# A change to a kernel

A Trainium2 kernel in Tile. Each change is traced through the code before it is run; then its result is given, and at the end why.

## The inputs

From the reference program:

~~~python
D_MODEL = 1024
BATCH = 1
SEQ = 256
DEPTH = 2
N_MIXERS = 2
N_POOL_GROUPS = 4
POOL_GROUP = D_MODEL // N_POOL_GROUPS
POOL_WINDOWS = (2, 4, 8, 16)
N_HEADS = 16
QK_NOPE = 64
QK_ROPE = 32
V_HEAD = 64
Q_LORA = D_MODEL // 4
KV_LORA = D_MODEL // 8
ROPE_THETA = 10000.0
D_FF = 11 * D_MODEL // 4
Q_BLOCK = 128
EPS = 1e-6
N_MOD = 9
N_POOL_LAYERS = (DEPTH + 1) // 2
N_MLA_LAYERS = DEPTH // 2
ATTN_SCALE = (QK_NOPE + QK_ROPE) ** -0.5
DEPTH_2 = 1
N_HEADS_A = 8
N_KV_HEADS_A = 2
HEAD_DIM_A = 64
IDX_HEADS = 8
IDX_DIM = 64
TOPK_MAX = 256
CONV_CH = 512
CONV_WIDTH = 31
N_MEM = 256
MEM_HEADS = 4
MEM_HEAD_DIM = 128
N_BRANCHES = 3
N_GROUPS = 4
EXPERTS_PER_GROUP = 8
N_EXPERTS = N_GROUPS * EXPERTS_PER_GROUP
TOP_K_INNER = 2
D_FF_EXPERT = 256
IN_COLS = sum(SPLIT_SIZES)
_drawn_inputs = setup_inputs
def setup_inputs(seed=0):
    out = dict(first_inputs(seed))
    for name, value in second_inputs(seed + 1).items():
        if name != "x":
            out[name + "_2"] = value
    return out
def setup_inputs(seed=0):
    import zlib
    import numpy as np
    out = dict(_drawn_inputs(seed))
    spreads = {}
    factors = {'pool_b': 2.883,
     'mla_q_norm': 4.269,
     'g_mix_2': 3.305,
     'b_gate_2': 8.0,
     'g_qa_2': 8.0,
     'g_ka_2': 8.0,
     'g_idx_k_2': 5.437,
     'conv_b_2': 8.0,
     'ln_g_2': 15.05,
     'ln_b_2': 37.712,
     'g_mem_2': 8.0,
     'g_qm_2': 8.0,
     'g_km_2': 8.0,
     'b_rg_2': 64.0,
     'b_re_2': 58.167,
     'g_ffn_2': 7.681}
    for name, (base, spread) in spreads.items():
        noise = np.random.default_rng([zlib.crc32(name.encode()), seed]).standard_normal(out[name].shape)
        drawn = base * np.exp(spread * noise) if base else spread * noise
        out[name] = __import__('jax').numpy.asarray(drawn.astype(out[name].dtype))
    for name, factor in factors.items():
        out[name] = (out[name] * factor).astype(out[name].dtype)
    return out
~~~

## The kernel

This version passes the check below. Parts that the changes do not touch are left out, as marked.

~~~python
from contextlib import ExitStack, contextmanager
import numpy as np
import concourse.bacc as bacc
import concourse.bass as bass
import concourse.tile as tile
from concourse import mybir
from concourse.bass_utils import run_bass_kernel_spmd
F32 = mybir.dt.float32
F32R = mybir.dt.float32r
AF = mybir.ActivationFunctionType
OP = mybir.AluOpType
AX = mybir.AxisListType
PSUM = bass.MemoryType.PSUM
S = 256
D = 1024
# ... lines 16 to 18 left out
N_EXP = 32
SLOTS = 64
# ... lines 21 to 26 left out
WARM = 2, 2, 4, 2
MAN = {mybir.EngineType.PE, mybir.EngineType.SP}
UNIT = 1024
# ... lines 30 to 97 left out
def pool_window():
# ... lines 99 to 101 left out
    for g, w in enumerate(WINDOWS):
        lo, hi = np.clip(t - w // 2, 0, S), np.clip(t + w // 2, 0, S)
# ... lines 104 to 187 left out
def col_array(a):
    out = []
    for name, w in COLS:
        out.append(np.reshape(a[name], (w, 128)).T)
# ... lines 192 to 194 left out
CONSTS = [("ident", 128), ("o1024", 128), ("ones", 128), ("mhalf", 32), ("o512", 128),
          ("rope32", 64), ("rope64", 128), ("causal", 512), ("half", 2), ("quarter", 4),
          ("before", 128), ("fold", 128), ("iota", 64), ("iota8", 8), ("slot", 1)]
BIG = 3e38
GONE = -3.3e38
NEG = -1e30
# ... lines 201 to 211 left out
def const_array():
# ... lines 213 to 215 left out
    causal = np.where(q[None, :] <= q[:, None], BIG, -BIG).astype(np.float32)
    rows = lambda v: np.broadcast_to(np.asarray(v, np.float32).reshape(1, -1), (128, np.size(v)))
    c = {
        "ident": np.eye(128, dtype=np.float32),
# ... lines 220 to 227 left out
        "causal": causal.reshape(2, 128, S).transpose(1, 0, 2).reshape(128, 512),
# ... lines 229 to 232 left out
        "quarter": (i[:, None] // 32 == np.arange(4)),
    }
    return np.ascontiguousarray(np.concatenate([c[n] for n, _ in CONSTS], 1).astype(np.float32))
class Feed:
    def __init__(self, b, stream, blocks, raw_bufs, unit_bufs):
# ... lines 238 to 245 stand in the diff
        self.taken = []
        self.slot_of = {}
        self.left = [len(blk) for blk in blocks]
        self.loaded = 0
        for _ in range(min(self.R, len(blocks))):
            self.load()
    def load(self):
        i = self.loaded
        if i < len(self.blocks):
            n = len(self.blocks[i]) * UNIT
# ... lines 256 to 261 left out
    def src(self, k):
        i, q, _ = self.units[k]
        assert i < self.loaded
        return self.raw[i % self.R][:, q * UNIT:(q + 1) * UNIT]
    def can(self):
# ... lines 267 to 270 left out
        return i < self.loaded and (not needs_place(u) or bool(self.open))
# ... lines 272 to 277 left out
    def start_now(self):
        k = self.started
        u = self.units[k][2]
        if needs_place(u):
            s = self.slot_of[k] = self.open.pop(0)
            if u[0] != "mem":
                self.nc.scalar.copy(self.hi[s], self.src(k))
        self.started += 1
    def end_now(self):
# ... lines 287 to 290 left out
        elif u[0] == "mem":
            self.b.mem_unit(k, self.src(k))
        elif needs_place(u):
            s = self.slot_of[k]
            self.nc.vector.tensor_sub(self.lo[s], self.src(k), self.hi[s].bitcast(F32))
# ... lines 296 to 307 left out
    def until(self, u):
        k = self.place[u]
# ... lines 310 to 314 left out
    def place(self):
# ... lines 316 to 318 left out
    def take(self, u, hold=False):
        k = self.until(u)
        s = self.slot_of[k]
        if not hold:
            self.taken.append(s)
        return self.hi[s], self.lo[s]
    def free(self, n=1):
        self.open += self.taken[:n]
        del self.taken[:n]
    def whole(self, u):
        k = self.until(u)
# ... lines 330 to 342 stand in the diff
COMMON = ("sqa", "sq", "sqh", "z", "diag", "ry", "gc", "shc", "scc", "rc", "rce")
class Build:
    def __init__(self, tc, ins, keep, psum):
        self.tc, self.nc, self.ins, self.keep = tc, tc.nc, ins, keep
        banks = [psum.tile([128, 512], F32, name=f"bank{i}") for i in range(8)]
        self.F, self.Y = banks[:4], banks[4:]
        self.co, ncol = col_offsets()
        self.cols = keep.tile([128, ncol], F32, name="cols")
        self.ko, ncon = const_offsets()
        self.last = self.ko["before"]
        self.con = keep.tile([128, self.last], F32, name="con")
# ... lines 354 to 357 left out
        self.rows = keep.tile([128, nrow], F32, name="rows")
        self.x = keep.tile([128, KT, S], F32, name="x")
        self.early = self.ko["mhalf"] + 32
        self.gate = []
        self.rings = {}
    pt_bufs = rope_bufs = 2
    share = False
    def first_loads(self, pool):
        nc, c, n = self.nc, self.ins["c"], self.early
        self.mod = [pool.tile([128, 72], F32, name=f"mod{l}") for l in range(2)]
        self.sc = pool.tile([128, D], F32, name="sc")
        nc.scalar.dma_start(self.sc, bass.AP(tensor=c.tensor, offset=c.offset, ap=[[0, 128], [1, D]]))
# ... lines 370 to 373 left out
        nc.scalar.activation(self.sc, self.sc, AF.Silu)
# ... lines 375 to 381 left out
    def streams(self, pool):
        self.stream = lambda name, dtype: pool.tile([128, KT, 258], dtype, name=name, tag=name)
        self.hh, self.hl = self.stream("hh", F32R), self.stream("hl", F32R)
        self.r = pool.tile([128, S], F32, name="r")
        for h in (self.hh, self.hl):
# ... lines 387 to 393 left out
    def const(self, name):
        o, n = self.ko[name], dict(CONSTS)[name]
        if o >= self.last:
            return self.con2[:, o - self.last:o - self.last + n]
        return self.con[:, o:o + n]
    @contextmanager
    def behind(self):
        with ExitStack() as st:
            for i in self.gate:
# ... lines 403 to 405 left out
    def phase(self, name):
        old = self.tmp
        with self.tc.tile_pool(name=name, bufs=1) as self.tmp:
            yield
        self.tmp = old
    def t(self, name, shape, dtype=F32, bufs=2, tag=None):
        if name in self.rings:
            self.rings[name].append(self.rings[name].pop(0))
            return self.rings[name][-1]
        pool = self.base if name in COMMON else self.tmp
        kw = {} if tag is None else {"tag": tag}
        return pool.tile([128] + list(shape), dtype, name=name, bufs=bufs, **kw)
    def ada_unit(self, u, raw):
        _, l, t = u
        self.nc.vector.scalar_tensor_tensor(raw, raw, 1.0, self.sc, op0=OP.mult, op1=OP.mult,
                                            accum_out=self.mod[l][:, t:t + 1])
# ... lines 422 to 457 left out
    def spread_cols(self, rc, bank, out=None):
        nc = self.nc
        d = self.t("diag", [2, 128], bufs=1)
        nc.vector.tensor_scalar(d[:, 0], self.const("ident"), rc[:, 0:1], None, op0=OP.mult)
# ... lines 462 to 466 left out
    def squares(self, pairs, added=3):
# ... lines 468 to 482 left out
    def mm3(self, out, w, x, start, stop):
        nc = self.nc
        for i, (a, b) in enumerate(((w[0], x[0]), (w[1], x[0]), (w[0], x[1]))):
            nc.tensor.matmul(out, a, b, start=start and i == 0, stop=stop and i == 2,
                             skip_group_check=True)
    def split(self, hi, lo, src):
        self.nc.scalar.copy(hi, src)
        self.nc.vector.tensor_sub(lo, src, hi.bitcast(F32))
    def split_scaled(self, hi, lo, src, scale):
        a = self.nc.scalar.activation(hi, src, AF.Copy, scale=scale)
        return a, self.nc.vector.scalar_tensor_tensor(lo, src, scale, hi.bitcast(F32), op0=OP.mult, op1=OP.subtract)
    def pair(self, name, shape, src, bufs=2):
        hi, lo = self.t(name + "h", shape, F32R, bufs), self.t(name + "l", shape, F32R, bufs)
        self.split(hi, lo, src)
        return hi, lo
# ... lines 498 to 501 left out
    def normal(self, k, sh, sca):
        nc = self.nc
        z = self.t("z", [S], bufs=self.rope_bufs)
        hi, lo = self.h_at(k)
# ... lines 506 to 508 left out
        nc.scalar.activation(hi, z, AF.Identity, bias=sh[:, k:k + 1])
# ... lines 510 to 520 left out
    def post(self, y2, g, sca, fill=(), gated=True):
        nc = self.nc
        self.gate = []
        fill = fill or (lambda: self.warm(WARM[0], self.F[3]), lambda: self.warm(WARM[1], self.F[2]))
# ... lines 525 to 533 left out
        def lo_part(k):
            hi, lo = self.h_at(k)
# ... lines 536 to 558 left out
    def ffn(self, l, s, pre=None):
        nc, f, F, Y = self.nc, self.feed, self.F, self.Y
        w, act = {}, {}
        def bank(j):
# ... lines 563 to 665 left out
    def pool(self):
        nc, f, F, Y = self.nc, self.feed, self.F, self.Y
        tok = [slice(0, 128), slice(128, 256)]
        A, G = (F[0], F[1]), ((F[2], F[3]), (Y[0], Y[1]))
        pw = [f.take(("pw", q)) for q in range(2)]
        at = lambda ps, g: ps[g // 2][:, (g % 2) * S:(g % 2 + 1) * S]
        for kt in range(KT):
# ... lines 673 to 679 left out
        for q in range(2):
            nc.scalar.copy(sw[:, q], A[q])
        rc = self.rstd_cols(self.squares(self.xs), Y[2], "o1024")
        gs = [(self.t(f"ps{t}h", [2, 512], F32R, 1), self.t(f"ps{t}l", [2, 512], F32R, 1)) for t in range(2)]
        for q in range(2):
            for t in range(2):
                v = self.t("pg", [512], bufs=2)
                nc.vector.scalar_tensor_tensor(v, G[t][q], rc[:, t:t + 1], sw[:, q], op0=OP.mult, op1=OP.add)
                self.split(gs[t][0][:, q], gs[t][1][:, q], v)
# ... lines 689 to 694 left out
        for g in range(4):
            ps = (Y[3], F[0], F[1], Y[2])[g]
            for d in range(2):
                for t in range(2):
                    for i in range(2):
                        c = (g % 2) * S + d * 128
                        nc.tensor.matmul(ps[:, d * S:(d + 1) * S], gs[t][i][:, g // 2, c:c + 128],
                                         pm[t][:, g * S:(g + 1) * S], start=d == 0 and t == 0 and i == 0,
                                         stop=t == 1 and i == 1, skip_group_check=True)
# ... lines 704 to 706 left out
            for d in range(2):
                k = 2 * g + d
                nc.scalar.activation(y[:, k], m[:, d], AF.Identity, bias=bs[:, k:k + 1],
                                     scale=self.col("pool_scale", k))
        f.free(2)
        return y
    def transposed(self, out, src):
        self.nc.tensor.transpose(out, src, self.const("ident"))
    def rope(self, out, src, table, t, heads, half):
        nc = self.nc
        tab = self.const(table).rearrange("p (c t h) -> p c t h", c=2, t=2)
# ... lines 718 to 720 left out
        for c, (u, v), op in ((0, (x1, x2), OP.subtract), (1, (x2, x1), OP.add)):
# ... lines 722 to 726 left out
    def softmax(self, src, scale=None, cols=None):
        nc = self.nc
        mx, nb, sm, rs = (self.t("sm" + c, [2], bufs=3) for c in "mbsr")
        nc.vector.tensor_reduce(mx, src, axis=AX.X, op=OP.max)
        p = self.t("smp", [2, S], bufs=self.pt_bufs)
        if cols is None:
            nc.vector.tensor_scalar(nb, mx, -scale, None, op0=OP.mult)
        else:
            nc.vector.scalar_tensor_tensor(nb, mx, -1.0, cols, op0=OP.mult, op1=OP.mult)
        for b in range(2):
            nc.scalar.activation(p[:, b], src[:, b], AF.Exp, bias=nb[:, b:b + 1],
                                 scale=scale if cols is None else cols[:, b:b + 1], accum_out=sm[:, b:b + 1])
        nc.vector.reciprocal(rs, sm)
        nc.vector.tensor_scalar(p[:, 0], p[:, 0], rs[:, 0:1], None, op0=OP.mult)
        if self.share:
            nc.scalar.activation(p[:, 1], p[:, 1], AF.Copy, scale=rs[:, 1:2])
        else:
            nc.vector.tensor_scalar(p[:, 1], p[:, 1], rs[:, 1:2], None, op0=OP.mult)
        return p
    def by_key(self, p, bank):
        pt = bank.rearrange("p (a b) -> p a b", a=2)
# ... lines 748 to 754 stand in the diff
    def mla_shift(self):
        def piece(n):
            for q in (2 * n, 2 * n + 1):
                w = self.feed.take(("li", q), True)
                for k in (2 * q, 2 * q + 1):
                    c = slice((k % 2) * 416, (k % 2 + 1) * 416)
                    self.mm3(self.F[0][:, :416], self.shift_at(k), (w[0][:, c], w[1][:, c]), k == 0, k == KT - 1)
        return lambda: piece(0), lambda: piece(1)
    def mla(self):
        nc, f, F, Y = self.nc, self.feed, self.F, self.Y
        tok = [slice(0, 128), slice(128, 256)]
        parts = self.squares(self.xs, 2)
        for k in range(KT):
            w = f.held(("li", k // 2))
            rhs = tuple(p[:, (k % 2) * 416:(k % 2 + 1) * 416] for p in w)
            for out, x in ((F[1], self.h_at(k, tok[0])), (F[2], self.h_at(k, tok[1]))):
                self.mm3(out[:, :416], x, rhs, k == 0, k == KT - 1)
# ... lines 772 to 775 left out
        two = lambda name, shape: tuple(self.t(name + c, shape, F32R, 1) for c in "hl")
        cqT, kvT, krT = two("cqT", [2, S]), two("kvT", [S]), self.t("krT", [S], F32R, 1)
# ... lines 778 to 780 left out
        nc.scalar.copy(sw, F[0][:, :416])
        for c in (slice(0, 256), slice(256, 416)):
            for t in range(2):
                nc.vector.scalar_tensor_tensor(lat[:, t, c], F[1 + t][:, c], rc[:, t:t + 1], sw[:, c],
                                               op0=OP.mult, op1=OP.add)
# ... lines 786 to 788 left out
        for c in range(2):
            self.split_scaled(cqT[0][:, c], cqT[1][:, c], Y[0][:, c * S:(c + 1) * S], self.col("mla_q_norm", c))
        ss = self.t("lss", [2, 2], bufs=1)
        jk = self.t("ljk", [S], bufs=1)
        for i, (c, n) in enumerate(((slice(256, 384), 128), (slice(0, 256), 256))):
            for t in range(2):
                nc.scalar.activation(jk[:, :n], lat[:, t, c], AF.Square, scale=float(n) ** -0.5,
# ... lines 796 to 799 left out
        for t in range(2):
            for k in range(2):
                c = slice(k * 512, (k + 1) * 512)
                self.mm3(Y[2 + t], (cqT[0][:, k, tok[t]], cqT[1][:, k, tok[t]]), (w[0][:, c], w[1][:, c]),
# ... lines 804 to 810 left out
        for t in range(2):
# ... lines 812 to 815 left out
            self.split(k2[:, t, :, 0], k2[:, t, :, 1], twice)
        for t in range(2):
            self.transposed(Y[1][:, tok[t]], kv[:, t])
        self.split(*kvT, Y[1][:, :S])
# ... lines 820 to 857 left out
    def attend_stages(self, kv, cqT, kvT, krT, qr, rq):
        b, nc, f = self, self.nc, self.feed
        F, Y = self.F, self.Y
# ... lines 861 to 864 left out
        qn, ql, q2, qt, p, pt = {}, {}, {}, {}, {}, {}
        of = lambda w, h: tuple(a[:, (h % 8) * 128:(h % 8 + 1) * 128] for a in w[h // 8])
        class Stages:
# ... lines 868 to 893 left out
            def scores(self, h):
                ps, q = S2[h % 2], ql[h // 2]
                for t in range(2):
                    out = ps[:, t * S:(t + 1) * S]
                    b.mm3(out, (q[0][:, h % 2, tok[t]], q[1][:, h % 2, tok[t]]), kvT, t == 0, False)
                    nc.tensor.matmul(out, qt[h // 2][:, h % 2, tok[t]], krT, start=False, stop=True,
                                     skip_group_check=True)
# ... lines 901 to 933 left out
    def whole_tile(self, ps, unit, x, start=True):
        w, done = self.feed.whole(unit)
        for k in range(KT):
            self.nc.tensor.matmul(ps, w[:, k * 128:(k + 1) * 128], x[:, k], start=start and k == 0, stop=k == KT - 1,
                                  skip_group_check=True)
        done()
    def feature_tile(self, ps, unit, x):
        w = self.feed.take(unit)
        for k in range(KT):
            c = slice(k * 128, (k + 1) * 128)
            self.mm3(ps, (w[0][:, c], w[1][:, c]), x[k], k == 0, k == KT - 1)
        self.feed.free()
    def mem_unit(self, k, src):
        nc, u = self.nc, self.feed.units[k][2]
        s = self.feed.slot_of[k]
        hi, lo = self.feed.hi[s], self.feed.lo[s]
        for i in range(4):
            c = slice(i * S, (i + 1) * S)
            self.split_scaled(hi[:, c], lo[:, c], src[:, c], self.col("g_mem_2", 4 * u[1] + i))
        src = src.rearrange("p (k t) -> p k t", k=4)
        for i in (0, 2):
            first = u[1] == 0 and i == 0
            sq = self.memsq if first else self.msq
            nc.scalar.activation(sq, src[:, i:i + 2], AF.Square)
            if not first:
                nc.vector.tensor_add(self.memsq, self.memsq, sq)
    def mem_products(self, name, banks):
        f = self.feed
        m = [f.take(("mem", q), True) for q in range(2)]
        at = lambda k, t: tuple(p[:, (k % 4) * S + t * 128:(k % 4) * S + (t + 1) * 128] for p in m[k // 4])
        def part(q):
            w = f.take((name, q))
            for i in range(2):
                k = 2 * q + i
                c = slice(i * 512, (i + 1) * 512)
                for t in range(2):
                    self.mm3(banks[t], at(k, t), (w[0][:, c], w[1][:, c]), k == 0, k == KT - 1)
# ... lines 971 to 973 left out
    def tokens(self, banks, name, units, n, per, between=None):
        f = self.feed
        for q in range(units):
            w = f.take((name, q))
            for i in range(min(per, KT - per * q)):
                k = per * q + i
                c = slice(i * n, (i + 1) * n)
                for t in range(2):
                    self.mm3(banks[t][:, :n], self.h_at(k, slice(t * 128, (t + 1) * 128)), (w[0][:, c], w[1][:, c]),
# ... lines 983 to 987 left out
    def head_scale(self, src, heads, dim, name):
        nc = self.nc
        ss = self.t(name + "s", [2, heads], bufs=1)
        for t in range(2):
            sq = self.t("smp", [2, S], bufs=self.pt_bufs).rearrange("p a b -> p (a b)")[:, :heads * dim]
            nc.scalar.activation(sq, src[:, t], AF.Square, scale=float(dim) ** -0.5)
            nc.vector.tensor_reduce(ss[:, t], sq.rearrange("p (h d) -> p h d", h=heads), axis=AX.X, op=OP.add)
        r = self.rsqrt(ss.rearrange("p a b -> p (a b)"), 2 * heads, name)
        return r.rearrange("p (a b) -> p a b", a=2)
    def turn_tiles(self, dst, src, banks):
        for q in range(2):
# ... lines 999 to 1002 left out
            self.split(dst[0][:, 2 * q:2 * q + 2].rearrange("p a b -> p (a b)"),
                       dst[1][:, 2 * q:2 * q + 2].rearrange("p a b -> p (a b)"), banks[q])
    def mixer(self, rc, rcm):
        nc, f, F, Y = self.nc, self.feed, self.F, self.Y
        tok = [slice(0, 128), slice(128, 256)]
        two = lambda name, shape, tag=None: tuple(
            self.base.tile([128] + shape, F32R, name=name + c, bufs=1, tag=(tag or name) + c) for c in "hl")
        wide = lambda name, tag: self.base.tile([128, KT * S], F32, name=name, bufs=1, tag=tag)
# ... lines 1011 to 1033 stand in the diff
                self.whole_tile(ps, ("gt", k), xn)
            else:
                self.feature_tile(ps, ("gt", k), xp)
            nc.scalar.activation(self.gates[:, k % 8], ps, AF.Tanh, scale=0.5, bias=hb[:, k:k + 1])
        def gated(dst, q):
            g = self.gates[:, 2 * q:2 * q + 2]
            nc.vector.scalar_tensor_tensor(dst.rearrange("p a b -> p (a b)"), g.rearrange("p a b -> p (a b)"), 1.0,
                                           self.Y[q], op0=OP.add, op1=OP.mult)
        with self.phase("early"):
            kr, qm = halves(wide("tok0", "M"))
            qis, qir = halves(wide("tok1", "G"))
# ... lines 1045 to 1051 stand in the diff
            self.tokens((F[0], F[1]), "qi", 4, 512, 2, lambda q: q == 0 and self.spread_cols(rc, Y[3], self.r))
            rk = self.head_scale(kr, 4, 128, "mkr")
            for t in range(2):
                for h in range(4):
                    c = slice(h * 128, (h + 1) * 128)
                    nc.vector.scalar_tensor_tensor(kr[:, t, c], kr[:, t, c], rk[:, t, h:h + 1], self.row("g_km_2"),
                                                   op0=OP.mult, op1=OP.mult)
            for t in range(2):
                nc.scalar.activation(qis[:, t], F[t], AF.Copy, scale=rc[:, t:t + 1])
            self.indexer_keys(kvs)
# ... lines 1062 to 1065 left out
            for t in range(2):
                nc.scalar.activation(qm[:, t], F[2 + t], AF.Copy, scale=rc[:, t:t + 1])
# ... lines 1068 to 1074 left out
            kq = self.attention_keys(kvs, vp)
            self.tokens((Y[2], Y[3]), "qa", 4, 512, 2)
            xn, q2 = (self.stream(n, F32) for n in ("hh", "hl"))
# ... lines 1078 to 1082 left out
            for t in range(2):
                nc.scalar.activation(qas[:, t], Y[2 + t], AF.Copy, scale=rc[:, t:t + 1])
            p, pt = {}, {}
            def scores(h):
                ps = F[2 + h % 2]
                for b in range(2):
                    self.mm3(ps[:, b * S:(b + 1) * S], (qmT[0][:, h, tok[b]], qmT[1][:, h, tok[b]]),
                             (km[0][:, h], km[1][:, h]), b == 0, b == 1)
                p[h] = self.softmax(ps.rearrange("p (a b) -> p a b", a=2), cols=rm[:, :, h])
            def values(h):
                c = slice(h * 128, (h + 1) * 128)
# ... lines 1094 to 1102 stand in the diff
            for h in range(7):
                if h < 4:
                    self.linear_unit(h, F[h % 2], u, xn)
                if h == 0:
                    self.turn_tiles(km, kr, (Y[0], Y[1]))
                    self.turn_tiles(qmT, qm, (Y[2], Y[3]))
# ... lines 1109 to 1118 left out
                if 2 <= h < 6:
                    pt[h - 2] = self.by_key(p.pop(h - 2), Y[0])
                if h == 6:
                    indexed(4, 6)
                if h >= 3:
                    values(h - 3)
                f.pump(2)
            indexed(6, 8)
# ... lines 1127 to 1156 stand in the diff
                self.rows_product(("br", 2, k), (om[0][:, k], om[1][:, k]), k == 0, k == 3)
            hi, lo = self.stream("hl", F32R), two("xl", [4, S], "D")
            xp = [(hi[:, k, :S], lo[k // 4][:, k % 4]) for k in range(KT)]
            for k in range(KT):
                self.split(*xp[k], xn[:, k])
            m = eight(wide("m", "M"))
            self.gates = eight(wide("gates", "G"))
            for h in range(8):
                gate(16 + h, F[h % 2])
# ... lines 1166 to 1170 left out
            for i in range(2, 11):
                if i < 8:
                    scores(i)
                if i < 10:
                    pt[i - 2] = self.by_key(p.pop(i - 2), F[1])
                    gate(i - 2, Y[i % 2])
# ... lines 1177 to 1179 left out
            f.release(("mem", 1))
            self.Y, self.F = [Y[2], Y[3], F[2], F[3]], [Y[0], Y[1], F[0], F[1]]
            F = self.F
            for k in range(4):
                self.rows_product(("br", 0, k), (oa[0][:, k], oa[1][:, k]), k == 0, k == 3)
            for q in range(4):
                d = self.t("gd", [2, S], bufs=1)
                gated(d, q)
                nc.vector.tensor_add(m[:, 2 * q:2 * q + 2], m[:, 2 * q:2 * q + 2], d)
            self.gates = eight(wide("gates", "G"))
            self.conv(u, yc)
            ob = self.stream("hh", F32R)
            ob = [(ob[:, i, :S], ob[:, 4 + i, :S]) for i in range(4)]
            self.conv_norm(yc, ob, F[2], F[3], lambda lo, hi: [gate(8 + k, F[k % 2]) for k in range(lo, hi)])
            w = [f.take(("br", 1, k)) for k in range(4)]
            for d in range(KT):
                for k in range(4):
                    c = slice(d * 128, (d + 1) * 128)
                    self.mm3(self.yt(d), (w[k][0][:, c], w[k][1][:, c]), ob[k], d % 2 == 0 and k == 0, k == 3)
            f.free(4)
            hi, lo = self.stream("hl", F32R), two("ml", [4, S], "D")
            for q in range(4):
# ... lines 1202 to 1205 left out
                self.split_scaled(hi[:, t, :S], lo[q // 2][:, 2 * (q % 2):2 * (q % 2) + 2], m[:, t], 0.5)
            self.Y, self.F = F, self.Y
            for k in range(KT):
                self.rows_product(("wo", k), (hi[:, k, :S], lo[k // 4][:, k % 4]), k == 0, k == KT - 1)
            for q in range(4):
                nc.vector.tensor_add(self.xs(q), self.xs(q), self.y2(q))
            self.hh, self.hl = self.stream("hh", F32R), self.stream("hl", F32R)
            f.until(("eu", 0, 2))
    def indexer_keys(self, kvs):
        nc = self.nc
        rk = self.head_scale(kvs[:, :, 256:320], 1, 64, "ki")
        self.kd, ki = self.t("kd", [2, 128], bufs=1), self.t("kin", [2, 128], bufs=1)
        self.wi = self.t("wi", [2, 8], bufs=1)
        for t in range(2):
            nc.vector.scalar_tensor_tensor(ki[:, t, :64], kvs[:, t, 256:320], rk[:, t], self.row("g_idx_k_2"),
# ... lines 1221 to 1223 left out
        nc.vector.tensor_scalar(self.wi, kvs[:, :, 320:328], float(np.float32(8) ** np.float32(-0.5)), None, op0=OP.mult)
    def attention_keys(self, kvs, vp):
        nc = self.nc
        rk = self.head_scale(kvs[:, :, :128], 2, 64, "ka")
        ka, kr = self.t("kin", [2, 128], bufs=1), self.t("kq", [2, 128], bufs=1)
        heads = lambda a, h: a.rearrange("p (h d) -> p h d", h=h)
        for t in range(2):
            for h in range(2):
# ... lines 1232 to 1238 stand in the diff
        nc = self.nc
        heads = lambda a, h: a.rearrange("p (h d) -> p h d", h=h)
        rq = self.head_scale(qas, 8, 64, "qa")
        g = self.row("g_qa_2")[:, None, :].to_broadcast([128, 8, 64])
        for t in range(2):
# ... lines 1244 to 1247 left out
    def linear_unit(self, i, bank, u, x):
        nc = self.nc
        for half, unit in ((0, i), (1, 4 + i)):
            self.whole_tile(bank[:, half * S:(half + 1) * S], ("cv", unit), x, half == 0)
            self.feed.pump()
        g = self.t("glg", [S], bufs=1, tag="ra")
        nc.scalar.activation(g, bank[:, S:], AF.Tanh, scale=0.5)
        nc.vector.scalar_tensor_tensor(u[:, i, 30:], g, 1.0, bank[:, :S], op0=OP.add, op1=OP.mult)
    def conv(self, u, yc):
        nc = self.nc
        for i in range(4):
            for j in range(31):
                w = self.col("conv_w_2", i * 31 + j)
                if j == 0:
                    nc.vector.tensor_scalar(yc[:, i], u[:, i, :S], w, None, op0=OP.mult)
                else:
                    nc.vector.scalar_tensor_tensor(yc[:, i], u[:, i, j:j + S], w, yc[:, i], op0=OP.mult, op1=OP.add)
            nc.scalar.activation(yc[:, i], yc[:, i], AF.Identity, scale=0.5, bias=self.col("conv_b_2", i))
    def index_score(self, h, ps, qiT, kiT, wi, sc, tok):
        nc = self.nc
        for b in range(2):
            self.mm3(ps[:, b * S:(b + 1) * S], (qiT[0][:, h // 2, tok[b]], qiT[1][:, h // 2, tok[b]]),
                     (kiT[0][:, h % 2], kiT[1][:, h % 2]), b == 0, b == 1)
        nc.scalar.activation(ps, ps, AF.Relu, scale=0.125)
        re = ps.rearrange("p (a b) -> p a b", a=2)
        for b in range(2):
            if h == 0:
                nc.vector.tensor_scalar(sc[:, b], re[:, b], wi[:, b, h:h + 1], 0.0, op0=OP.mult, op1=OP.add)
# ... lines 1276 to 1282 stand in the diff
        for b in range(2):
            for _ in range(8):
# ... lines 1285 to 1294 stand in the diff
        for i in range(4):
            nc.tensor.matmul(bank[:, :S], self.const("o512"), y[:, i], start=i == 0, stop=i == 3)
# ... lines 1297 to 1305 stand in the diff
        fill(FILL[0], FILL[1])
        rc = self.rstd_cols(sq, bank2, "o512")
        fill(FILL[1], FILL[2])
        self.table(AF.Silu)
        self.spread_cols(rc, bank, rl)
        for i in range(4):
            z = self.t("lnz", [S])
            nc.vector.scalar_tensor_tensor(z, y[:, i], self.col("ln_g_2", i), rl, op0=OP.mult, op1=OP.mult)
            nc.scalar.activation(z, z, AF.Silu, bias=self.col("ln_b_2", i))
            self.split(*ob[i], z)
        fill(FILL[2], 8)
    def small(self, name, shape):
        return self.base.tile([128] + shape, F32, name=name, bufs=1)
    def first_of(self, v, shape, name):
        nc = self.nc
        m, c, lo = self.small(name + "m", shape[:-1]), self.small(name + "c", shape), self.small(name + "l", shape[:-1])
        full = [128] + shape
        wide = lambda a: a[..., None].to_broadcast(full)
        iota = self.const("iota8")[:, :shape[-1]]
        iota = iota[(slice(None),) + (None,) * (len(shape) - 1)].to_broadcast(full)
        return c, m, [lambda: nc.vector.tensor_reduce(m, v, axis=AX.X, op=OP.max),
                      lambda: nc.vector.tensor_tensor(c, v, wide(m), op=OP.is_equal),
                      lambda: nc.vector.scalar_tensor_tensor(c, c, -100.0, iota, op0=OP.mult, op1=OP.add),
                      lambda: nc.vector.tensor_reduce(lo, c, axis=AX.X, op=OP.min),
                      lambda: nc.vector.tensor_tensor(c, c, wide(lo), op=OP.is_equal)]
    def route(self, logits, rc, h2_part):
        nc, O, B = self.nc, self.Y, self.F
        gl, el = self.small("lgg", [2, 4]), self.small("lge", [8, 8])
        o = self.ro["b_rg_2"][0]
        for c, out in ((slice(4, 36), el.rearrange("p (t g) e -> p t (g e)", t=2)), (slice(0, 4), gl)):
            for t in range(2):
                nc.vector.scalar_tensor_tensor(out[:, t], logits[:, t, c], rc[:, t:t + 1],
                                               self.rows[:, o + c.start:o + c.stop], op0=OP.mult, op1=OP.add)
# ... lines 1339 to 1344 left out
        nc.vector.scalar_tensor_tensor(e2, o1, -BIG, el, op0=OP.mult, op1=OP.add)
# ... lines 1346 to 1353 left out
        ps = O[2][:, :2 * N_EXP]
        nc.tensor.matmul(ps[:, :N_EXP], self.const("before"), mask[:, 0], start=True, stop=True, skip_group_check=True)
        nc.tensor.matmul(ps[:, N_EXP:], self.const("ones"), mask[:, 0], start=False, stop=False, skip_group_check=True)
        nc.tensor.matmul(ps[:, N_EXP:], self.const("before"), mask[:, 1], start=False, stop=True, skip_group_check=True)
        h2_part(0)
        nc.vector.scalar_tensor_tensor(self.rank, ps.rearrange("p (t e) -> p t e", t=2), 1.0, mask, op0=OP.add, op1=OP.mult)
        return gl, og, gm, o1, m1, o2, m2
    def weights(self, gl, og, gm, o1, m1, o2, m2):
# ... lines 1362 to 1364 left out
        for t in range(2):
            nc.scalar.activation(ge[:, t], gl[:, t], AF.Exp, bias=ng[:, t:t + 1], accum_out=gs[:, t:t + 1])
# ... lines 1367 to 1369 left out
        two = lambda a: a.rearrange("p (t g) -> p t g", t=2)
        nc.vector.scalar_tensor_tensor(two(w1), two(w2), 1.0, gs[:, :, None].to_broadcast([128, 2, 4]),
                                       op0=OP.add, op1=OP.mult)
# ... lines 1373 to 1386 left out
        ps = O[2][:, :2 * N_EXP]
        nc.tensor.matmul(ps, self.const("ones"), n.rearrange("p t e -> p (t e)"), start=True, stop=True)
        nl = self.small("nl", [1])
        nc.vector.tensor_reduce(nl, ps, axis=AX.X, op=OP.add)
        nc.vector.tensor_copy(self.n_late, nl)
    def moe(self):
        nc, f, O, B = self.nc, self.feed, self.Y, self.F
# ... lines 1394 to 1468 left out
    def experts(self, h2, oh, rows, then):
        nc, f, O, B = self.nc, self.feed, self.Y, self.F
        xt, yb = {}, {}
        Y = B[2:]
# ... lines 1473 to 1501 left out
        own = [slice(0, SLOTS), slice(SLOTS, 2 * SLOTS)]
# ... lines 1503 to 1515 left out
        def place(p, G):
            sel = self.t("sel", [2, 2, SLOTS], F32R, 2)
            ident = self.const("ident")[:, :2 * N_EXP].rearrange("p (a e) -> p a e", a=2)[:, :, 2 * p:2 * p + 2]
            nc.scalar.copy(sel, ident[:, :, :, None].to_broadcast([128, 2, 2, SLOTS]))
            sel = sel.rearrange("p a e s -> p a (e s)")
            for i, (c, part) in enumerate(((1, 0), (0, 0), (0, 1))):
                nc.tensor.matmul(G[:, S * (i > 0):S * (i > 0) + S], sel[:, c], rows[part], start=i == 0, stop=i != 1,
                                 skip_group_check=True)
            s, c = self.t("sct", [S], F32R, 2), self.t("scw", [1], bufs=2)
            nc.vector.tensor_scalar(s, G[:, :S], self.const("slot"), None, op0=OP.is_equal)
# ... lines 1526 to 1555 left out
        self.gate = []
# ... lines 1557 to 1584 left out
    def overflow(self, h2, late, blocks):
        nc, O, B = self.nc, self.Y, self.F
# ... lines 1587 to 1600 left out
        for e in range(N_EXP):
# ... lines 1602 to 1606 left out
            nc.tensor.matmul(cw, self.const("ident")[:, e:e + 1].to_broadcast([128, 128]), lT, start=True, stop=True)
# ... lines 1608 to 1618 left out
            for i in range(2):
                for d in range(KT):
                    out = O[d // 2][:, (d % 2) * S:(d % 2 + 1) * S]
                    nc.tensor.matmul(out, w[:, 4 + i, d * 128:(d + 1) * 128], a[:, i],
                                     start=e == 0 and i == 0 and d % 2 == 0, stop=e == N_EXP - 1 and i == 1,
                                     skip_group_check=True)
        self.finish()
    def finish(self):
        nc, O, B = self.nc, self.Y, self.F
# ... lines 1628 to 1631 left out
def body(tc, ins, out, stop=None):
    nc = tc.nc
    with tc.tile_pool(name="keep", bufs=1) as keep, tc.tile_pool(name="ps", bufs=1, space=PSUM) as psum, \
            tc.manual_schedule(engines=MAN), tc.tile_pool(name="t0", bufs=1) as t0:
# ... lines 1636 to 1642 left out
        rcx, rcm = t0.tile([128, 2], F32, name="rcx"), t0.tile([128, 2], F32, name="rcm")
        b.memsq = t0.tile([128, 2, S], F32, name="memsq")
        b.msq = t0.tile([128, 2, S], F32, name="msq")
        with tc.tile_pool(name="t1", bufs=1) as b.base:
# ... lines 1647 to 1688 left out
            F, Y = b.F, b.Y
# ... lines 1690 to 1700 left out
        with tc.tile_pool(name="t2", bufs=1) as b.base:
# ... lines 1702 to 1708 left out
        with tc.tile_pool(name="t3", bufs=1) as b.base:
# ... lines 1710 to 1725 left out
    tiles = lambda x: np.ascontiguousarray(x.T.reshape(KT, 128, S).transpose(1, 0, 2))
# ... lines 1727 to 1748 left out
~~~

## The check

Each version is built for the chip and then run in the instruction-level simulator with its race detector on. The run must end, and the outputs must be finite and agree with the reference within bounds. A version can fail by a data race, a semaphore race, a deadlock, NaN or inf, wrong values, a read of memory that it has not written, or a refusal by the build. The simulator fills memory that was never written with NaN and refuses most reads of bytes that still belong to an earlier tile. Tile gives a tile its slot at its first write; tiles of one tag take their slots in the order in which the code first writes them, while other ready work may be reordered; a deadlock over slots is found when the kernel is built.

## Change 1, to the kernel above

~~~diff
--- before.py
+++ after.py
@@ -238,8 +238,7 @@
         self.b, self.nc, self.stream, self.blocks = b, b.nc, stream, blocks
         self.R, self.U = raw_bufs, unit_bufs
         self.raw = [b.keep.tile([128, BLK], F32, name=f"raw{i}") for i in range(self.R)]
-        self.hi = [b.keep.tile([128, UNIT], F32R, name=f"whi{i}", tag=f"whi{i}") for i in range(self.U)]
-        self.lo = [b.keep.tile([128, UNIT], F32R, name=f"wlo{i}") for i in range(self.U)]
+        self.hi, self.lo = (list(a) for a in zip(*(self.places(s) for s in range(self.U))))
         self.units = [(i, q, u) for i, blk in enumerate(blocks) for q, u in enumerate(blk)]
         self.started = self.ended = 0
         self.open = list(range(self.U))
@@ -330,13 +329,16 @@
         return self.src(k), lambda: self.finish(k)
     def as_float(self, u):
         s = self.slot_of[self.place[u]]
-        a, self.hi[s] = self.b.keep.tile([128, UNIT], F32, name="wf", tag=f"whi{s}"), None
+        a = [self.b.keep.tile([128, UNIT], F32, name=f"wf{c}", tag=f"w{c}{s}") for c in ("hi", "lo")]
+        self.hi[s] = self.lo[s] = None
         return a
     def release(self, u):
         s = self.slot_of[self.place[u]]
         if self.hi[s] is None:
-            self.hi[s] = self.b.keep.tile([128, UNIT], F32R, name=f"whi{s}", tag=f"whi{s}")
-        self.open.append(self.slot_of[self.place[u]])
+            self.hi[s], self.lo[s] = self.places(s)
+        self.open.append(s)
+    def places(self, s):
+        return [self.b.keep.tile([128, UNIT], F32R, name=f"w{c}{s}", tag=f"w{c}{s}") for c in ("hi", "lo")]
     def held(self, u):
         s = self.slot_of[self.place[u]]
         return self.hi[s], self.lo[s]
@@ -748,7 +750,9 @@
         for kt in range(2):
             for b in range(2):
                 self.transposed(pt[:, kt, b * 128:(b + 1) * 128], p[:, b, kt * 128:(kt + 1) * 128])
-        return self.pair("pt", [2, S], pt, self.pt_bufs)
+        out = self.t("pt", [2, S], bufs=self.pt_bufs)
+        self.nc.scalar.copy(out, pt)
+        return out
     def masked(self, dst, src, name, n):
         for i in range(n):
             self.split_scaled(dst[0][:, i], dst[1][:, i], src, self.const(name)[:, i:i + 1])
@@ -1011,23 +1015,20 @@
         halves = lambda a: [a[:, 1024 * i:1024 * (i + 1)].rearrange("p (t c) -> p t c", t=2) for i in range(2)]
         eight = lambda a: a.rearrange("p (k t) -> p k t", k=KT)
         h8 = lambda a: a.rearrange("p (h d) -> p h d", h=8)
-        vm, km, qmT, om = two("vm", [2, 512], "A"), two("km", [4, S], "B"), two("qmT", [4, S], "C"), two("om", [4, S], "D")
+        vm, km, qmT, om = self.base.tile([128, 2, 512], F32, name="vm", bufs=1), two("km", [4, S], "B"), two("qmT", [4, S], "C"), two("om", [4, S], "D")
         kiT = two("kiT", [2, S], "K")
-        vp = [two("vp%d" % i, [2, 128]) for i in range(2)]
+        vp = [self.base.tile([128, 2, 128], F32, name="vp%d" % i, bufs=1) for i in range(2)]
         u = self.t("u", [4, S + 30], bufs=1)
         yc = self.t("yc", [4, S], bufs=1)
         hb = self.t("hb", [24], bufs=1)
         nc.vector.memset(u[:, :, :30], 0.0)
         nc.vector.tensor_scalar(hb, self.col("b_gate_2", 0, 24), 0.5, None, op0=OP.mult)
         for i in range(2):
-            for c in range(2):
-                nc.vector.memset(vp[i][c].bitcast(F32), 0.0)
+            nc.vector.memset(vp[i], 0.0)
         qiT = tuple(a.rearrange("p (k t) -> p k t", k=4) for a in f.held(("mem", 0)))
         more = [[a[:, i * 512:(i + 1) * 512].rearrange("p (a b) -> p a b", a=2) for i in range(2)]
-                for a in (f.as_float(("mem", 1)), f.held(("mem", 1))[1])]
-        self.rings = {"smp": [self.base.tile([128, 2, S], F32, name="smp")] + more[0]}
-        for c, a in zip("hl", more[1]):
-            self.rings["pt" + c] = [self.base.tile([128, 2, S], F32R, name="pt" + c, tag="pt" + c), a]
+                for a in f.as_float(("mem", 1))]
+        self.rings = {n: [self.base.tile([128, 2, S], F32, name=n)] + a for n, a in zip(("smp", "pt"), more)}
         def gate(k, bank):
             ps = bank[:, (k % 2) * S:(k % 2 + 1) * S]
             if k >= 16:
@@ -1045,7 +1046,7 @@
             for t in range(2):
                 nc.scalar.activation(kr[:, t], F[t], AF.Copy, scale=rcm[:, t:t + 1])
             for t in range(2):
-                self.split_scaled(vm[0][:, t], vm[1][:, t], F[2 + t], rcm[:, t:t + 1])
+                nc.scalar.activation(vm[:, t], F[2 + t], AF.Copy, scale=rcm[:, t:t + 1])
             kvs = self.t("kvs", [2, 328], bufs=1)
             for t in range(2):
                 nc.vector.tensor_scalar(kvs[:, t], Y[t][:, :328], rc[:, t:t + 1], None, op0=OP.mult)
@@ -1094,9 +1095,9 @@
                 out = Y[1][:, (h % 2) * S:(h % 2 + 1) * S]
                 a = pt.pop(h)
                 for kt in range(2):
-                    self.mm3(out, (vm[0][:, kt, c], vm[1][:, kt, c]), (a[0][:, kt], a[1][:, kt]), kt == 0, kt == 1)
+                    nc.tensor.matmul(out, vm[:, kt, c], a[:, kt], start=kt == 0, stop=kt == 1, skip_group_check=True)
                 self.split(om[0][:, h], om[1][:, h], out)
-            sc, bias = self.msq, self.memsq
+            sc = self.msq
             def indexed(lo, hi):
                 for h in range(lo, hi):
                     self.index_score(h, (F[2], Y[3])[h % 2], qiT, kiT, self.wi, sc, tok)
@@ -1127,30 +1128,32 @@
             f.release(("mem", 0))
             qaT = two("qaT", [4, S], "B")
             self.turn_tiles(qaT, qar, (F[0], F[1]))
-            self.index_select(sc, bias)
             kaT = two("kaT", [2, S], "K")
             for t in range(2):
                 self.transposed(F[2][:, tok[t]], kq[:, t])
             self.masked(kaT, F[2][:, :S], "half", 2)
         with self.phase("late"):
             oa = two("oa", [4, S], "C")
+            bias, ident = self.t("bias", [2, S], F32R, 1), self.t("identr", [128], F32R, 1)
+            nc.scalar.copy(ident, self.const("ident"))
+            self.index_select(sc, self.memsq, bias)
             p, pt = {}, {}
             def scores(i):
                 j, g = i // 2, i % 2
                 ps = F[2 + i % 2]
                 for b in range(2):
                     self.mm3(ps[:, b * S:(b + 1) * S], (qaT[0][:, j, tok[b]], qaT[1][:, j, tok[b]]),
-                             (kaT[0][:, g], kaT[1][:, g]), b == 0, b == 1)
-                s = self.t("ats", [2, S], bufs=1)
-                nc.vector.tensor_add(s, ps.rearrange("p (a b) -> p a b", a=2), bias)
-                p[i] = self.softmax(s, 0.125)
+                             (kaT[0][:, g], kaT[1][:, g]), b == 0, False)
+                nc.tensor.matmul(ps, ident, bias.rearrange("p a b -> p (a b)"), start=False, stop=True,
+                                 skip_group_check=True)
+                p[i] = self.softmax(ps.rearrange("p (a b) -> p a b", a=2), 0.125)
             def values(i):
                 j, g = i // 2, i % 2
                 out = F[0][:, :S]
                 a = pt.pop(i)
                 for kt in range(2):
-                    self.mm3(out, (vp[g][0][:, kt], vp[g][1][:, kt]), (a[0][:, kt], a[1][:, kt]),
-                             g == 0 and kt == 0, g == 1 and kt == 1)
+                    nc.tensor.matmul(out, vp[g][:, kt], a[:, kt], start=g == 0 and kt == 0, stop=g == 1 and kt == 1,
+                                     skip_group_check=True)
                 if g:
                     self.split(oa[0][:, j], oa[1][:, j], out)
             for k in range(4):
@@ -1232,7 +1235,7 @@
                 c = slice(h * 64, (h + 1) * 64)
                 nc.vector.scalar_tensor_tensor(ka[:, t, c], kvs[:, t, c], rk[:, t, h:h + 1], self.row("g_ka_2"),
                                                op0=OP.mult, op1=OP.mult)
-                self.split(vp[h][0][:, t, c], vp[h][1][:, t, c], kvs[:, t, 128 + h * 64:128 + (h + 1) * 64])
+                nc.scalar.copy(vp[h][:, t, c], kvs[:, t, 128 + h * 64:128 + (h + 1) * 64])
             self.rope(heads(kr[:, t], 2), heads(ka[:, t], 2), "rope64", t, 2, 32)
         return kr
     def attention_queries(self, qas, qar):
@@ -1276,7 +1279,7 @@
             else:
                 nc.vector.scalar_tensor_tensor(sc[:, b], re[:, b], wi[:, b, h:h + 1], sc[:, b],
                                                op0=OP.mult, op1=OP.add)
-    def index_select(self, sc, bias):
+    def index_select(self, sc, tmp, bias):
         nc = self.nc
         causal = self.const("causal").rearrange("p (a b) -> p a b", a=2)
         nc.vector.tensor_tensor(sc, sc, causal, op=OP.min)
@@ -1285,10 +1288,10 @@
                 m8 = self.t("m8", [8])
                 nc.vector.max(m8, sc[:, b])
                 nc.vector.match_replace(out=sc[:, b], in_to_replace=m8, in_values=sc[:, b], imm_value=GONE)
-        nc.vector.tensor_scalar(bias, causal, 0.0, None, op0=OP.is_gt)
-        nc.vector.scalar_tensor_tensor(bias.rearrange("p a b -> p (a b)"), sc.rearrange("p a b -> p (a b)"), GONE,
-                                       bias.rearrange("p a b -> p (a b)"), op0=OP.is_equal, op1=OP.mult)
-        nc.vector.tensor_scalar(bias, bias, -NEG, NEG, op0=OP.mult, op1=OP.add)
+        nc.vector.tensor_scalar(tmp, causal, 0.0, None, op0=OP.is_gt)
+        nc.vector.scalar_tensor_tensor(tmp.rearrange("p a b -> p (a b)"), sc.rearrange("p a b -> p (a b)"), GONE,
+                                       tmp.rearrange("p a b -> p (a b)"), op0=OP.is_equal, op1=OP.mult)
+        nc.vector.tensor_scalar(bias, tmp, -NEG, NEG, op0=OP.mult, op1=OP.add)
     def conv_norm(self, y, ob, bank, bank2, fill):
         nc = self.nc
         fill(0, FILL[0])
@@ -1297,9 +1300,7 @@
         sq = []
         for i in range(4):
             nc.vector.tensor_sub(y[:, i], y[:, i], bank[:, :S])
-            if i % 2 == 0:
-                two = self.base.tile([128, 2, S], F32, name="csq", tag="pt" + "hl"[i // 2])
-            s = two[:, i % 2]
+            s = self.rings["pt"][i // 2][:, i % 2]
             nc.scalar.activation(s, y[:, i], AF.Square)
             sq.append(s)
         rl = self.t("rl", [S], bufs=1)
~~~

### Trace

1. Hunks in order.
- `Feed.__init__`: `hi`/`lo` come from `places(s)`, tags `whi{s}` and `wlo{s}`.
- `as_float`: returns F32 tiles for both tags and sets both entries to None. `release` makes both anew.
- `by_key`: one F32 tile `pt` instead of a hi/lo pair.
- `mixer` set-up: `vm` and `vp` become single F32 tiles. Ring `smp` has the `whi` halves, ring `pt` the `wlo` halves.
- `vm` is written by one activation. Memory `values` is one matmul per `kt`.
- `index_select` moves to "late", with scratch `memsq` and an F32R `bias`. `ident` is new. The mask is added by matmul in `F[2 + i % 2]`, and `ats` goes.
- `vp` is written by one copy.
- `conv_norm`: the squares go to `self.rings["pt"][i // 2]`, and the `csq` tiles go.

2. `places`: the generator passed to `zip(*...)` runs after `self.b` is set. Each call gives a list [hi, lo], and zip yields U his and U los. Names and tags match the former use, except that `lo` now has an explicit tag. `as_float` needs its own `tag=` to share the slot. This closes.

3. `as_float(("mem", 1))` sets `lo[s]` to None. Does anything use it before the release? The former `f.held(("mem", 1))[1]` is gone from the set-up, and `held(("mem", 0))` names another slot. `mem_products` took its pieces before this point. The float tiles get their bytes only after every reader of the F32R tiles, the last of which are the memory products. Printed code leaves no reader of `lo[s]` until `release` refills it.

4. Rings: `more[0]` is the two halves of `wfhi`, `more[1]` those of `wflo`, each 512 floats viewed as [2, 256]. `rings["pt"]` = [base tile, wflo half 0, wflo half 1]. `t` pops the front, appends it and returns it. Trip 1 returns the base tile, trip 2 half 0, trip 3 half 1, trip 4 the base tile. At most two `pt` entries are live (`by_key` for h-2, `values` for h-3), so three places suffice. Each is written by `scalar.copy` before its matmul reads it.

5. `by_key` has a second possible caller: `attend_stages` keeps a `pt` dict, and its body is partly left out. If it indexed a pair, a single tile would break it. Those lines are not printed, so nothing is concluded.

6. The matmuls in `values`: `vm[:, kt, c]` is [128, 128] F32 and `a[:, kt]` is [128, 256] F32, so both operands share a dtype. `start` holds at kt 0 and accumulation at kt 1. `vm` is written for t = 0 and 1, each 512 columns, from `F[2 + t]`. `vp[h]` is zeroed by memset and then columns `h*64..` are copied, which keeps the former layout. These are legal and equivalent.

7. Mask by matmul: b = 0 starts the group and clears the written-bits of the whole bank. b = 1 finds clear bits and overwrites columns 256..511. The identity matmul with `start=False` then covers all 512 columns, one 2 KiB bank, with every bit set, so it adds. The Trainium skill's PSUM page states this per-bank rule. `bias` is 1*1e30-1e30 = 0 for chosen keys and -1e30 for others. Other rows contribute 0 times a finite number, so no NaN arises. The scale 0.125 gives -1.25e29, and the exponential gives 0. `softmax` reads PSUM as its one tensor input and writes `p` in SBUF.

8. `index_select` in "late": `sc` is `msq` in pool t0, outside the phases, so it outlives "early". `tmp` is `memsq`, fully written by `is_gt` before it is read. `bias` and `ident` are written before the first `scores`. Space: "late" swaps 2 KiB of `ats` for 2.5 KiB, while `base` loses the lo parts of `vm` (4 KiB) and `vp` (2 KiB). No shortage arises.

9. `conv_norm`: `s = self.rings["pt"][i // 2][:, i % 2]`. Which tiles are entries 0 and 1? `by_key` runs for h = 2..5 (4 calls) and for i = 2..9 (8 calls), 12 in all. 12 mod 3 = 0, so the ring is back at [base, wflo half 0, wflo half 1]. Trips i = 0, 1 write the base tile, and i = 2, 3 write wflo half 0. Under any rotation, two of the three entries include at least one wflo half, so the exact count does not matter.

10. Is wflo still the owner of its bytes there? Before it comes `f.release(("mem", 1))`, which does `self.hi[s], self.lo[s] = self.places(s)` and `self.open.append(s)`. Later units may be split into the new `wlo{s}` under the same tag, from a pool with bufs=1. The former code did not touch the ring halves after this release: its squares went to `csq` tiles on tags `pth`/`ptl` of `base`. The changed code writes `wflo` after the release and reads it again for the variance in `rstd_cols(sq, bank2, "o512")`.

11. Does a feed unit use slot s before that? Between the release and the squares come `rows_product(("br", 0, k))` for k = 0..3, then `fill(0, FILL[0])` with gates from 8 on, each a `feature_tile` that takes a place. `open.pop(0)` hands out slots first in, first out, so s is given to a unit in this stretch or just after. U and FILL are not printed, so the exact unit is unknown. The pump fills places ahead, and s is one of only a few.

12. Consequence: the new `wlo{s}` gets its slot at its first write, the `tensor_sub` in `end_now`, which needs the release of `wflo`. That release waits for all accessors of `wflo`, including the Square at i = 2, 3 and its readers. The Square needs `y` minus the mean, thus the `o512` matmul. PE is in `MAN`, so its order is as written: matmuls of a unit placed in s, from `br 0` or an early gate, stand before the `o512` matmul. They wait for the `tensor_sub`, which waits for `wflo`, which waits for the Square, which waits for the `o512` matmul behind them. That is a cycle over a slot.

13. If the unit in s were consumed only after the variance matmul, the wait would merely delay it. If the builder let the new tile in earlier, the Square would touch bytes of another tile. The printed rule for slots favours the cycle, since the old tile has not seen its last access.

14. Weighing: the arithmetic hunks close. The fault lies in `conv_norm` using a ring half of `("mem", 1)` after its release. It is met when the build assigns slots, before any value is computed. A stale-tile access is second, and a break in the unprinted caller of `by_key` third. The forecast is a deadlock over the `wlo{s}` slot.

Verdict before the run: it deadlocks (chance of passing: 14 in 100).

### Result

The version deadlocked.

~~~text
DeadlockException: Deadlock detected!
Tile wlo4_12125 (needed by I-12391, InstTensorTensor from kernel.py::294) is waiting for a slot of tag 'wlo4' (without tag= or offset=, a tile's tag is its name) of pool 'keep' (bufs=1); all of that tag's slots are held by wflo_10741.
If the tiles on a line above must be live at the same time, raise bufs= for their tag or give some of them another tag.
  line 1745, in kernel: with tile.TileContext(nc) as tc:
~~~

## Trying a fix

Steps 10 to 12 hold: `wlo4_12125`, needed by I-12391, waits for tag `wlo4`, held by `wflo_10741`, through the `conv_norm` line with `self.rings["pt"][i // 2]`. The squares need storage outside the released halves; `base` tags `pt` and `smp` are idle by then and cost no bytes.

~~~diff
--- before.py
+++ after.py
@@ -1301,5 +1301,7 @@
         for i in range(4):
             nc.vector.tensor_sub(y[:, i], y[:, i], bank[:, :S])
-            s = self.rings["pt"][i // 2][:, i % 2]
+            if i % 2 == 0:
+                two = self.base.tile([128, 2, S], F32, name="csq", tag=("pt", "smp")[i // 2])
+            s = two[:, i % 2]
             nc.scalar.activation(s, y[:, i], AF.Square)
             sq.append(s)
~~~

The last use of `wflo` now lies before the release of `("mem", 1)`, so slot 4 can pass on. The two `csq` tiles wait for softmax and transpose work that stands earlier, and both tags already hold 2 KiB. A later use of the old `smp` tile in left-out lines is unlikely, as its ring holds released halves too. The larger risk is a fault hidden so far, such as a left-out caller of `by_key` that still expects a pair. Chance of passing: 77 in 100.

The patched version passed the check.

The pass confirms that the released halves were the fault, and shows the two `csq` tiles on tags `pt` and `smp` fit; it was not run on a chip. The patch cures the fault: the squares get storage that still belongs to them. It gives up the ring entries as scratch and keeps the rest of change 1. That the `smp` tile has no later use rested on left-out lines, as the forecast said; the run showed no clash. The `csq` tile on tag `pt` waits also for the matmuls of `values`, which read the old `pt` tile, and not only for softmax and transpose work; those matmuls stand earlier too.

## Why change 1 failed

The rule is that a slot of a pool with `bufs=1` passes to the next tile of its tag only after the last access to the old tile; the message shows it at work, since `wflo_10741` still holds the slot. A late access alone only delays the next tile; the build deadlocks when that access waits in turn for work that needs the next tile. Before change 1 the squares had their own `csq` tiles on tags `pth` and `ptl` of `base`, so no printed line touched the borrowed halves after `f.release(("mem", 1))`.

On a chip. The build stops while the instructions are being ordered, so no program exists and nothing reaches a chip.

The trace in hindsight. Steps 9 to 12 decided it: the ring count, the release before the squares, and the PE order behind the slot wait. The message confirms the tag family and the holder, and its `InstTensorTensor` fits the `tensor_sub` in `end_now`. It does not name the matmuls in between, so the exact cycle of step 12 remains likely. Step 11 rested on the unprinted `U`, `FILL` and block order of the feed.

The patched version keeps the mask matmul, the single `vm`, `vp` and `pt`, and the same `by_key`. Its pass settles the doubt of step 5 for this check and agrees with steps 6 to 8 in the simulator, though no run tested those hunks alone. The stale access ranked second in step 14 cannot arise from the squares there, because they no longer use a ring entry.

To carry over. When scratch tiles are replaced by entries of a rotating ring that borrows a released buffer, count the ring's turns to see which entry each later use gets, and check each use of a borrowed entry that follows the release in the code: it must not wait, through its data or through a fixed engine order, for work that needs the slot's next tile.
